# A change to a kernel

A Trainium2 kernel in raw Bass. Each change is traced through the code before it is run; then its result is given, and at the end why.

## The inputs

From the reference program:

~~~python
D_MODEL = 1024
BATCH = 1
SEQ = 256
DEPTH = 2
GRID_W = 64
CTX_LEN = 256
HEAD_DIM = 64
ATTN_WIDTH = D_MODEL // 2
N_Q_HEADS = ATTN_WIDTH // HEAD_DIM
N_KV_HEADS = N_Q_HEADS // 4
GQA_GROUP = N_Q_HEADS // N_KV_HEADS
KV_WIDTH = N_KV_HEADS * HEAD_DIM
POOL_WINDOWS = (2, 4, 8, 16)
N_POOL_GROUPS = len(POOL_WINDOWS)
POOL_WIDTH = D_MODEL // 4
POOL_GROUP = POOL_WIDTH // N_POOL_GROUPS
N_FOURIER_GROUPS = 4
FOURIER_WIDTH = D_MODEL // 4
FOURIER_GROUP = FOURIER_WIDTH // N_FOURIER_GROUPS
MIX_WIDTH = ATTN_WIDTH + POOL_WIDTH + FOURIER_WIDTH
Q_END = ATTN_WIDTH
K_END = Q_END + KV_WIDTH
KV_END = K_END + KV_WIDTH
POOL_END = KV_END + POOL_WIDTH
IN_WIDTH = POOL_END + FOURIER_WIDTH
D_FF = -(-8 * D_MODEL // (3 * 256)) * 256
Q_BLOCK = 128
ROPE_THETA = 10000.0
EPS = 1e-6
CONV_WIDTH = 512
CONV_K = 31
N_HEADS = 8
QK_DIM = 64
V_DIM = 2 * QK_DIM
ATTN_WIDTH_2 = N_HEADS * V_DIM
QK_COLS = N_HEADS * 2 * QK_DIM
D_FF_2 = 4 * D_MODEL
ROPE_BASE = 10000.0
CONV_OFF = 0
def setup_inputs(seed=0):
    out = dict(first_inputs(seed))
    for name, value in second_inputs(seed + 1).items():
        if name != "x":
            out[name + "_2"] = value
    return out
def setup_inputs(seed=0):
    import zlib
    import numpy as np
    out = dict(_drawn_inputs(seed))
    spreads = {}
    factors = {'b_ada': 2.813,
     'g_mix': 5.12,
     'g_ffn': 3.017,
     'q_gain': 8.0,
     'k_gain': 8.0,
     'pool_scale': 7.207,
     'norm1_g_2': 8.0,
     'b_gate_2': 64.0,
     'q_norm_g_2': 28.929,
     'k_norm_g_2': 25.067,
     'lam_q_2': 3.752,
     'lam_k_2': 3.771,
     'attn_norm_g_2': 64.0,
     'b_dw_2': 64.0,
     'conv_ln_g_2': 64.0,
     'conv_ln_b_2': 64.0,
     'norm2_g_2': 6.733}
    for name, (base, spread) in spreads.items():
        noise = np.random.default_rng([zlib.crc32(name.encode()), seed]).standard_normal(out[name].shape)
        drawn = base * np.exp(spread * noise) if base else spread * noise
        out[name] = __import__('jax').numpy.asarray(drawn.astype(out[name].dtype))
    for name, factor in factors.items():
        out[name] = (out[name] * factor).astype(out[name].dtype)
    return out
~~~

## The kernel

This version passes the check below. Parts that the changes do not touch are left out, as marked.

~~~python
from contextlib import ExitStack
import numpy as np
import concourse.bass as bass
from concourse import mybir
P = 128
F32 = mybir.dt.float32
F32R = mybir.dt.float32r
ALU = mybir.AluOpType
ACT = mybir.ActivationFunctionType
AX_X = mybir.AxisListType.X
D = 1024
KD = D // P
NX = 256
NT = 512
HD = 64
# ... lines 16 to 22 left out
PPAD = 8
# ... lines 24 to 27 left out
ADA_BANKS = 3
# ... lines 29 to 31 left out
    by_k = False
    def __init__(self, kind=None, i=None, number=None, layer=None, src=None, k0=None, nk=None, n=None, role=None, m=None,
                 gain=None, func=None, dst=None, dst_free=None, other=None, free=None, gate=None, wk0=None, tile=None,
                 k=None, ready=None, mat=None, q=None, slot=None, slot_free=None, norm_done=None, block=None, item=None,
                 bank=None, half=None, which=None, stream=None, what=None, idx=None, h=None, j=None, glu=None, ev=None,
                 first=None, qslot=None, kslot=None, vslot=None, c0=None, keys=None, steps=None, units=None,
                 blocks=None, place=None, total=None, psum=None, sq=None, r=None, made=None,
                 ox=None, todo=None):
        self.kind, self.i, self.number, self.layer, self.src, self.k0 = kind, i, number, layer, src, k0
        self.nk, self.n, self.role, self.m, self.gain, self.func = nk, n, role, m, gain, func
        self.dst, self.dst_free, self.other, self.free, self.gate, self.wk0 = dst, dst_free, other, free, gate, wk0
        self.tile, self.k, self.ready, self.mat, self.q, self.slot = tile, k, ready, mat, q, slot
        self.slot_free, self.norm_done, self.block, self.item, self.bank, self.half = slot_free, norm_done, block, item, bank, half
        self.which, self.stream, self.what, self.idx, self.h, self.j = which, stream, what, idx, h, j
        self.glu, self.ev, self.first, self.qslot, self.kslot, self.vslot = glu, ev, first, qslot, kslot, vslot
        self.c0, self.keys, self.steps, self.units, self.blocks, self.place = c0, keys, steps, units, blocks, place
        self.todo = todo
        self.total, self.psum, self.sq, self.r, self.made, self.ox = total, psum, sq, r, made, ox
# ... lines 50 to 52 left out
    for layer in range(LAYERS):
        first = layer < 2
# ... lines 55 to 64 left out
def plan():
# ... lines 66 to 68 left out
    last = {}
    used = {}
    def signal(name, n=1):
        c[name] = c.get(name, 0) + n
        return name, c[name]
# ... lines 74 to 77 left out
        before = last.get((resource, slot))
        last[resource, slot] = release
        return slot, before
    def use_aux(s):
        s.aux_value = signal("aux_read")[1]
        s.aux_free = ("aux_read", s.aux_value - 1)
        s.rd = after("aux_read")
    def step(kind, **kw):
        s = Step(kind=kind, i=counts.get(kind, 0), **kw)
        counts[kind] = s.i + 1
        steps.append(s)
        return s
# ... lines 90 to 105 left out
        s.mix = signal("mix_ready", n)
    def qk_block(layer, mat, m, n, gain, sq="sq"):
        s = wb(layer, mat, m, "act", 0, KD, n, "q", gain=gain, sq=sq)
        s.sq_free = last.get((sq, 0))
        s.qg, s.qg_free = take("qg", 2, None)
        return s
    def rstd(k, n, ready, mat="ones", sq="sq", q=None):
        s = step("rstd", k=k, n=n, ready=ready, mat=mat, sq=sq, q=q)
        use_aux(s)
        s.y_free = last.get(("y", 0))
        s.ms_free = after("rstd_done")
        if q:
            s.block = q.layer // 2
            s.turned = signal("turn_ready")
            s.pt, s.pt_free = take("pt", 2 if s.block == 0 else 1, signal("turn_read"))
        return s
    def newton(r):
        s = step("newton", r=r, n=r.n)
        r.done = signal("rstd_done")
        last[r.sq, 0] = r.done
        return r
# ... lines 127 to 147 left out
    def turn_probs(item):
        s = step("T", item=item)
        s.pt = []
        for h in range(2 if item.first else 1):
            ev = signal("pt_read")
            pt, free = take("pt", 2 if item.first else 1, ev)
# ... lines 154 to 156 left out
        item.pt = s.pt
# ... lines 158 to 188 left out
    before = None
# ... lines 190 to 194 left out
        before = None
# ... lines 196 to 198 left out
        s.pt, s.pt_free = take("pt", 2 if made.layer < 2 else 1, s.ev)
        last[src, 0] = s.ev
        return s
    def ada(layer, bank, half, k, psum="sc"):
        s = step("ada", layer=layer, bank=bank, half=half, k=k, psum=psum)
        s.used = signal("ada_used")
        raw.append(("ada", s))
        if (half, k) == (0, 0):
            s.sc_free = last.get(("sc", 0)) if psum == "sc" else last.get(("pt", 1))
        if (half, k) == (1, KD - 1):
            s.mods = signal("mods_read")
            last[("sc", 0) if psum == "sc" else ("pt", 1)] = s.mods
            signal("mods_ready")
        return s
    def ada_list(layer, banks=range(ADA_BANKS)):
        return [(layer, b, h, k) for b in banks for h in range(2) for k in range(KD)]
# ... lines 215 to 223 left out
    def norm(layer, which, n, fill=(), r=None):
        r = r or newton(rstd(D, n, after("square_added")))
        for f in fill:
            f()
        s = step("nx", layer=layer, which=which, n=n, norm_done=r.done)
        s.act_free = ("wb_done", len(blocks))
        s.x0 = c.get("xn_ready", 0)
        signal("xn_ready", KD)
        s.h0 = c.get("xh_ready", 0)
        signal("xh_ready", KD)
        s.a0 = c.get("act_ready", 0)
        signal("act_ready", KD)
        last["y", 0] = after("act_ready")
        s.mods = ("mods_ready", layer * ADA_BANKS + (1 if which == 1 else 3))
        return s
    def resid(layer, mat, m, k0, nk, n, gate, squares=False, **kw):
# ... lines 240 to 251 left out
    def ffn(layer, n, fill, next_n):
        first = layer < 2
        todo = []
        groups = hidden_groups(layer)
        state = {}
# ... lines 257 to 279 left out
        def down(g, m):
            def go():
                k0 = groups[g][0]
# ... lines 283 to 300 left out
        spread(todo[2:], [lambda a=a: ada(*a) for a in fill])
    def q_items(first, qslot, kslot, vslot, tile, context, ready):
        out = []
        for stream in range(2 if context else 1):
            for qt in range(2):
                c0 = stream * NX + qt * P
                keys = (NX, NT) if stream else (0, NT)
# ... lines 308 to 317 stand in the diff
        held = {}
        def block(name, *args):
            def go():
                held[name] = qk_block(layer, *args) if name[0] in "kq" else w(*args[:-1], **args[-1])
# ... lines 322 to 326 left out
        def finish(name, dst, slot):
# ... lines 328 to 353 left out
        made = {}
# ... lines 355 to 399 left out
        for t in range(4):
            its = q_items(True, t % 2, 0, 0, t, both, (held["k", "done"], held["q%d" % t, "done"], held["vt"]))
            rest = work[t * per:(t + 1) * per]
            if t < 3:
                name = "q%d" % (t + 1)
                q = [block(name, "w_q", t + 1, n, "qg"), turn_norm(name), finish(name, "qT", (t + 1) % 2)]
# ... lines 406 to 408 left out
        last["kT", 0] = after("scores_done")
        last["v", 0] = after("pv_done")
        for m in range(KD):
# ... lines 412 to 421 stand in the diff
        tap_value = [0] * 4
        def conv_taps(count):
            todo = []
            for _ in range(count):
# ... lines 426 to 429 left out
                tap_value[t] = signal("tap_done")[1]
                todo.append((t, taps_done[t], before_it))
                taps_done[t] += 1
            if todo:
                step("tap", todo=todo, n=n, layer=layer, glu=[g.rel for g in glu])
        for t in range(4):
            g = w("w_cg", t, n, "sg", func=ACT.Sigmoid)
            g.qg, g.qg_free = take("sgl", 2, None)
            a = w("w_ca", t, n, "glu", other=g, free=last.get(("cz", 0)))
            if t == 0:
                together(g, a)
            last["sgl", g.qg] = a.rel
# ... lines 442 to 457 stand in the diff
            s.h0 = c.get("ln_h", 0)
# ... lines 459 to 472 stand in the diff
                held["k", h] = qk_block(layer, "w_k", h, NT, "kg", sq="sqo")
            def v_block():
                held["v", h] = w("w_v", h, NT, "v", dst="vf", dst_free=last.get(("vf", 0)))
            def q_block():
                held["q", h] = qk_block(layer, "w_q", h, n, "qg")
            def k_norm():
                held["k", h] = qk_norm(held["k", h])
            def q_norm():
# ... lines 481 to 485 left out
            def q_done():
                held["qr", h] = qk_finish(held["q", h], "qT", h % 2, last.get(("qT", h % 2)))
            return [q_block, k_block, q_norm, q_done, v_block, k_norm, k_done, v_turn]
        def out_norm(h):
            def square():
                s = step("osq", n=n, slot=h % 2)
                s.ready = held["o", h]
                s.sq_free = last.get(("sq", 0))
                s.done = signal("o_squared")
                held["os", h] = s.done
            def total():
                held["or", h] = rstd(P, n, held["os", h])
            def scale():
                r = newton(held["or", h])
                s = step("ox", n=n, h=h, norm_done=r.done, layer=layer, slot=h % 2)
                s.x = signal("ox_ready")
                s.hi = signal("ox_hi")
                last["y", 0] = s.x
                s.mix_free = None if h < 4 else ("wb_done", state["yconv_end"])
                held["ox", h] = s
            def low():
                s = step("oxlo", ox=held["ox", h])
                finish_mix(s)
                last["o", h % 2] = s.mix
# ... lines 510 to 516 stand in the diff
        for f in head_work(0):
# ... lines 518 to 525 stand in the diff
                it.oslot = h % 2
            def mark(h=h):
                held["o", h - 1] = after("o_ready")
            q_block, k_block, q_norm, q_done, v_block, k_norm, k_done, v_turn = head_work(h + 1) if h < 7 else [lambda: None] * 8
            square, total, scale, low = out_norm(h - 1) if h else [lambda: None] * 4
            mark = mark if h else lambda: None
            if both:
                groups = [[q_block], [], [mark, q_norm, q_done, k_block], [square], [k_norm, k_done, v_block],
                          [total, v_turn], [scale], [low]]
# ... lines 535 to 550 stand in the diff
            attend(its, [lambda g=g: [f() for f in g] for g in groups])
            last["kT", h % 2] = after("scores_done")
# ... lines 553 to 562 stand in the diff
        s.h0 = c.get("xh_ready", 0)
        signal("xh_ready", KD)
        s.a0 = c.get("act_ready", 0)
        signal("act_ready", KD)
        last["cz", 0] = after("act_ready")
        for m in range(KD):
# ... lines 569 to 575 stand in the diff
        norm_square(m, NT, None)
    r = rstd(D, NT, after("square_added"))
    for a in ada_list(0, [0])[8:]:
        ada(*a)
    newton(r)
# ... lines 581 to 589 stand in the diff
    stream, w_at = [], 0
    marks = {id(x): entry for entry in raw for x in [entry[1]]}
    extra = [e for e in raw if e[0] == "ctx2"]
    seen_wb = [s for s in steps if s.kind == "wb"]
    def split_upto(n):
        nonlocal w_at
        while w_at < min(n, len(blocks)):
            stream.append(("w", w_at))
# ... lines 598 to 621 left out
PLAN = plan()
def build(nc, xin, ctx2, vec, cvec, lamv, wsmall, const, stream, out):
# ... lines 624 to 626 left out
    with ExitStack() as ctx:
# ... lines 628 to 635 left out
        mix_lo = sb("mix_lo", [P, KD, NT], F32R)
# ... lines 637 to 649 left out
        stage = sb("stage", [P, 5248])
# ... lines 651 to 654 left out
        qg = sb("qg", [P, 2, NT])
        sq = sb("sq", [P, NT])
        ms = sb("ms", [P, NT])
        rs = sb("rs", [P, NT])
# ... lines 659 to 669 left out
        aux = bank("aux")
# ... lines 671 to 674 left out
        ident, ones, heads = part(P), part(P), part(P)
        swap = [part(P), part(P)]
        rope_c, rope_s = [part(NX), None], [part(NX), None]
        rope_c[1], rope_s[1] = part(NX), part(NX)
        dft = part(2 * 2 * NX).rearrange("p (j n) -> p j n", j=2)
        chan_c, chan_s = part(HD), part(HD)
        inv = part(2 * NX).rearrange("p (i t) -> p i t", i=2)
# ... lines 682 to 687 stand in the diff
        p_out = stage[:, 1088:2112].rearrange("p (i n) -> p i n", i=2)
        f_in = stage[:, 2112:2624]
        f_tok = stage[:, 2624:3136].rearrange("p (t n) -> p t n", t=4)
        f_dft = stage[:, 3136:4160].rearrange("p (c n) -> p c n", c=2)
        p_sum = [stage[:, 4160:4704].rearrange("p (s n) -> p s n", s=2),
                 stage[:, 4704:5248].rearrange("p (s n) -> p s n", s=2)]
# ... lines 694 to 699 stand in the diff
            a = VEC[layer, name][0] + j
            return vecs[:, a:a + n]
        names = """wb_done out_act out_dve hi_ready lo_ready ada_used mods_read mods_ready square_done square_added
            aux_ready aux_read guess_ready rstd_done xn_ready xh_ready act_ready qk_ready windows_done pt_ready pt_read
            scores_done max_ready score_exp p_ready pv_done mix_ready lin_hi hid_hi relu_done tap_done o_ready
            o_squared ox_ready ox_hi ln_sum ln_sq ln_x ln_h s_done ln_done vec_in cond_in x_in const_in ctx2_in small_in stored
            silu_ready turn_ready turn_read dve_seq act_seq pool_seq bank_zero lam_ready sum_exp""".split()
        S = {n: ctx.enter_context(nc.semaphore(n)) for n in names}
        landed = [ctx.enter_context(nc.semaphore(f"landed{j}")) for j in range(RAW)]
        block = ctx.enter_context(nc.Block())
        def wait(eng, what):
            if what is not None and what[1] > 0:
                eng.wait_ge(S[what[0]], what[1])
# ... lines 713 to 718 left out
        def _(sp):
# ... lines 720 to 724 left out
            for kind, what in plan_.units:
                if kind == "ctx2":
                    wait(sp, what)
                    sp.dma_start(x[:, :, NX:NT], ctx2).then_inc(S["ctx2_in"], 16)
# ... lines 729 to 751 left out
        def _(pe):
# ... lines 753 to 757 left out
            for s in steps:
                if s.kind == "lam":
                    pe.wait_ge(S["const_in"], 16)
                    pe.wait_ge(S["lam_ready"], 1)
                    nc.tensor.matmul(pvb[:, 0:4], ones[0:HD, :], lam_prod[:, :], start=True, stop=True).then_inc(S["lam_ready"], 1)
                elif s.kind == "ada":
# ... lines 764 to 771 left out
                    for q in range(4):
                        ins = nc.tensor.matmul(ada_bank[32 * q:32 * q + 2, s.half * NX:(s.half + 1) * NX],
                                               cv[:, s.layer // 2, s.k, :], u[:, q], start=(s.k == 0), stop=(s.k == KD - 1))
                    ins.then_inc(S["ada_used"], 1)
                elif s.kind == "wb" and (s.mate is None or s.number < s.mate.number):
# ... lines 777 to 783 left out
                    for k in range(s.nk):
# ... lines 785 to 787 left out
                        for g in group:
                            assert g.n <= s.n and g.nk == s.nk
                            ps = outb[g.out][:, 0:g.n]
                            wl = w_lo[:, g.number % HL, k * P:(k + 1) * P]
                            wh = w_hi[:, g.number % HL, k * P:(k + 1) * P]
                            nc.tensor.matmul(ps, wl, xh, start=(k == 0), stop=False)
                            nc.tensor.matmul(ps, wh, xl, start=False, stop=False)
                            ins = nc.tensor.matmul(ps, wh, xh, start=False, stop=(k == s.nk - 1))
                            if k == s.nk - 1:
                                ins.then_inc(S["wb_done"], 1)
                elif s.kind == "rstd":
# ... lines 799 to 805 stand in the diff
                        nc.tensor.matmul(ptb[s.pt][:, 0:NX], swap[s.block], qg[:, s.q.qg, 0:NX], start=True, stop=True)\
                            .then_inc(S["turn_ready"], 1)
                elif s.kind == "tt":
                    src = vf if s.src == "vf" else f_in
                    wait(pe, s.ready)
                    wait(pe, s.pt_free)
                    for t in range(s.n // P):
                        ins = nc.tensor.transpose(ptb[s.pt][:, t * P:(t + 1) * P], src[:, t * P:(t + 1) * P], ident)
                    ins.then_inc(S["pt_ready"], 1)
                elif s.kind == "dft":
                    wait(pe, s.ready)
                    wait(pe, s.aux_free)
                    for j in range(2):
                        ins = nc.tensor.matmul(aux[:, :], f_tok[:, 2 * s.stream + j, :], dft[:, j, :], start=(j == 0), stop=(j == 1))
                    ins.then_inc(S["aux_ready"], 1)
                elif s.kind == "dfc":
                    wait(pe, s.ready)
                    wait(pe, s.aux_free)
                    for g in range(2):
                        rows = slice(HD * g, HD * g + HD)
                        nc.tensor.matmul(aux[rows, 0:s.n], chan_c[rows, :], f_dft[rows, 0, 0:s.n], start=True, stop=False)
                        ins = nc.tensor.matmul(aux[rows, 0:s.n], chan_s[rows, :], f_dft[rows, 1, 0:s.n], start=False, stop=True)
                    ins.then_inc(S["aux_ready"], 1)
                elif s.kind == "lin":
# ... lines 830 to 835 left out
                    for g in range(2):
                        rows = slice(HD * g, HD * g + HD)
                        ins = nc.tensor.matmul(aux[rows, 0:s.n], small[rows, w_at, :], src[rows], start=True, stop=True)
                    ins.then_inc(S["aux_ready"], 1)
                elif s.kind == "S":
# ... lines 841 to 845 left out
                    for h in range(2):
                        rows = slice(HD * h, HD * h + HD)
                        ins = nc.tensor.matmul(scb[h][:, 0:b - a], q_t[rows, it.qslot, it.c0:it.c0 + P],
                                               k_t[rows, it.kslot, a:b], start=True, stop=True)
                    ins.then_inc(S["scores_done"], 1)
                elif s.kind == "T":
# ... lines 852 to 854 left out
                    for h, t in enumerate(s.pt):
                        wait(pe, t.free)
                        for k in range((b - a) // P):
                            ins = nc.tensor.transpose(ptb[t.bank][:, k * P:(k + 1) * P], e_t[:, 2 * it.e + h, k * P:(k + 1) * P], ident)
                        ins.then_inc(S["pt_ready"], 1)
                elif s.kind == "PV":
                    it = s.item
                    a, b = it.keys
                    nk = (b - a) // P
                    wait(pe, it.ready[2])
                    wait(pe, s.pv_free)
                    for h, t in enumerate(it.pt):
                        wait(pe, t.ev)
                        rows = slice(HD * h, HD * h + HD) if it.first else slice(0, P)
                        for k in range(nk):
                            ins = nc.tensor.matmul(pvb[rows, 0:P], v_t[:, it.vslot, a // P + k, rows], p_t[:, t.slot, k, :],
                                                   start=(k == 0), stop=(k == nk - 1))
                    ins.then_inc(S["pv_done"], 1)
# ... lines 873 to 879 stand in the diff
            tables = [None]
            def exp_tables():
                if tables[0] != "exp":
                    nc.scalar.preload_act_table_set("natural_log_exp_and_others")
                    tables[0] = "exp"
            def link(ins):
                chain[0] += 1
                ins.then_inc(S["act_seq"], 1)
# ... lines 888 to 906 left out
            for s in steps:
# ... lines 908 to 913 left out
                elif s.kind == "wb":
                    split_hi(s.number + AHEAD)
                    hidden_hi()
                    ps = outb[s.out][:, 0:s.n]
                    if s.role == "q":
# ... lines 919 to 925 stand in the diff
                        act.wait_ge(S["wb_done"], s.number + 1)
                        dst = vf if s.dst == "vf" else f_in
                        nc.scalar.copy(dst[:, 0:s.n], ps).then_inc(S["out_act"], 1)
                    elif s.role == "pool":
                        wait(act, s.dst_free)
                        act.wait_ge(S["wb_done"], s.number + 1)
                        nc.scalar.copy(p_in[:, s.m, 0:s.n // NX, PPAD:PPAD + NX],
                                       ps.rearrange("p (s n) -> p s n", n=NX)).then_inc(S["out_act"], 1)
                    elif s.role == "sg":
                        wait(act, s.qg_free)
                        act.wait_ge(S["wb_done"], s.number + 1)
                        tables[0] = None
                        nc.scalar.activation(e_t[:, s.qg, 0:s.n], ps, s.func).then_inc(S["out_act"], 1)
                    elif s.role == "sig":
                        wait(act, s.qg_free)
# ... lines 941 to 946 left out
                    elif s.role == "sqr":
                        wait(act, s.sg_free)
                        act.wait_ge(S["wb_done"], s.number + 1)
                        nc.scalar.activation(e_t[:, s.sg, 0:s.n], ps, ACT.Relu).then_inc(S["relu_done"], 1)
                        held.append(s)
                elif s.kind == "nacc":
# ... lines 953 to 958 left out
                    if s.m:
                        wait(act, s.qg_free)
                        nc.scalar.activation(qg[:, s.qg, 0:s.n], x[:, s.m, 0:s.n], ACT.Square).then_inc(S["square_done"], 1)
                    else:
                        wait(act, s.sq_free)
                        nc.scalar.activation(sq[:, 0:s.n], x[:, s.m, 0:s.n], ACT.Square).then_inc(S["square_done"], 1)
                elif s.kind == "rstd":
# ... lines 966 to 968 left out
                    act.wait_ge(S["aux_ready"], s.aux_value)
                    ln = nc.scalar.activation(rs[:, 0:s.n], aux[:, 0:s.n], ACT.Ln, scale=1.0 / s.k, bias=eps[:, 0:1])
                    ln.then_inc(S["ln_done"], 1)
                    nc.scalar.activation(ms[:, 0:s.n], aux[:, 0:s.n], ACT.Identity, scale=1.0 / s.k, bias=eps[:, 0:1])\
# ... lines 973 to 979 stand in the diff
                    c1 = 0 if s.which == 1 else 24
                    for m in range(KD):
                        act.wait_ge(S["xn_ready"], s.x0 + m + 1)
                        t = e_t[:, m % 2, :]
                        for h in halves(s.n):
                            cols = slice(h * NX, (h + 1) * NX)
                            ins = nc.scalar.activation(t[:, cols], t[:, cols], ACT.Identity,
                                                       scale=mods[:, s.layer, c1 + 8 + m, h:h + 1],
# ... lines 988 to 992 left out
                elif s.kind == "tt":
                    dst = v_t[:, s.slot[1], :, :] if s.slot[0] == "v" else f_tok
# ... lines 995 to 997 left out
                    nc.scalar.copy(dst[:, 0:nt, :], ptb[s.pt][:, 0:s.n].rearrange("p (t n) -> p t n", n=P)).then_inc(S["pt_read"], 1)
                elif s.kind == "lin":
                    act.wait_ge(S["aux_read"], s.aux_value)
                    nc.scalar.copy(mix_hi[:, s.tile, 0:s.n], vf[:, 0:s.n]).then_inc(S["lin_hi"], 1)
                elif s.kind == "E":
# ... lines 1003 to 1007 left out
                    for h in range(2):
                        ins = nc.scalar.activation(e_t[:, 2 * it.e + h, 0:n], scb[h][:, 0:n], ACT.Exp, scale=HD ** -0.5,
                                                   bias=smax[:, it.e, h:h + 1], accum_out=ssum[:, it.e, h:h + 1])
                    ins.then_inc(S["score_exp"], 1)
# ... lines 1012 to 1019 left out
                elif s.kind == "O" and s.item.first:
# ... lines 1021 to 1023 left out
                elif s.kind == "osq":
                    wait(act, s.ready)
                    wait(act, s.sq_free)
                    nc.scalar.activation(sq[:, 0:s.n], o_rows[s.slot][:, 0:s.n], ACT.Square).then_inc(S["o_squared"], 1)
                elif s.kind == "ox":
# ... lines 1029 to 1044 stand in the diff
                elif s.kind == "merge":
                    wait(act, s.s_done)
                    wait(act, s.act_free)
                    for m in range(KD):
                        nc.scalar.copy(act_hi[:, m, 0:s.n], merged[:, m, 0:s.n]).then_inc(S["xh_ready"], 1)
        @block.gpsimd
        def _(pool):
            chain = [0]
            def link(ins):
                chain[0] += 1
                ins.then_inc(S["pool_seq"], 1)
                pool.wait_ge(S["pool_seq"], chain[0])
            for s in steps:
# ... lines 1058 to 1062 left out
                for i in range(2):
# ... lines 1064 to 1071 left out
                    for g, t in enumerate((top, bottom)):
                        rows = slice(HD * g, HD * g + HD)
                        for h in range(ns):
                            dst = p_out[rows, i, h * NX:(h + 1) * NX]
                            link(nc.gpsimd.tensor_tensor(dst, t[rows, h, PPAD:PPAD + NX], inv[rows, i, :], ALU.mult))
                            ins = nc.gpsimd.tensor_tensor(dst, dst, u[rows, h, PPAD:PPAD + NX], ALU.subtract)
                            if (i, g, h) == (1, 1, ns - 1):
                                ins.then_inc(S["windows_done"], 1)
# ... lines 1080 to 1082 left out
        def _(dve):
            chain = [0]
            held = []
            def link(ins):
                chain[0] += 1
                ins.then_inc(S["dve_seq"], 1)
# ... lines 1089 to 1110 left out
            for s in steps:
# ... lines 1112 to 1135 left out
                elif s.kind == "wb":
                    ps = outb[s.out][:, 0:s.n]
# ... lines 1138 to 1148 left out
                    elif s.role == "sqr":
                        dve.wait_ge(S["relu_done"], s.relu[1])
                        wait(dve, s.hf_free)
                        nc.vector.tensor_tensor(e_t[:, 2 + s.hf, 0:s.n], e_t[:, s.sg, 0:s.n], ps, ALU.mult).then_inc(S["out_dve"], 1)
# ... lines 1153 to 1155 left out
                    elif s.role == "glu":
# ... lines 1157 to 1161 left out
                        nc.vector.tensor_tensor(z_pad[:, s.m, 0:s.n // NX, PAD:PAD + NX],
                                                e_t[:, s.other.qg, 0:s.n].rearrange("p (s n) -> p s n", n=NX),
                                                ps.rearrange("p (s n) -> p s n", n=NX), ALU.mult).then_inc(S["out_dve"], 1)
                    elif s.role == "resid":
                        wait(dve, s.mods)
                        dve.wait_ge(S["wb_done"], s.number + 1)
                        for h in halves(s.n):
                            cols = slice(h * NX, (h + 1) * NX)
                            ins = nc.vector.scalar_tensor_tensor(
                                out=x[:, s.m, cols], in0=ps[:, cols], scalar=mods[:, s.layer, s.gate + s.m, h:h + 1],
                                in1=x[:, s.m, cols], op0=ALU.mult, op1=ALU.add)
                        ins.then_inc(S["out_dve"], 1)
                    elif s.role == "yconv":
                        dve.wait_ge(S["out_act"], s.other.rel[1])
                        dve.wait_ge(S["wb_done"], s.number + 1)
                        nc.vector.tensor_tensor(merged[:, s.m, 0:s.n], qg[:, s.other.qg, 0:s.n], ps, ALU.mult).then_inc(S["out_dve"], 1)
                    elif s.role == "yattn":
# ... lines 1179 to 1183 left out
                        nc.vector.tensor_tensor(t, qg[:, s.other.qg, 0:s.n], ps, ALU.mult).then_inc(S["out_dve"], 1)
                        dve.wait_ge(S["out_dve"], s.rel[1])
                        nc.vector.tensor_tensor(merged[:, s.m, 0:s.n], merged[:, s.m, 0:s.n], t, ALU.add).then_inc(S["s_done"], 1)
                elif s.kind == "nacc" and s.m:
                    dve.wait_ge(S["square_done"], s.sq_done[1])
                    if s.acc[1] > 1:
                        dve.wait_ge(S["square_added"], s.acc[1] - 1)
                    nc.vector.tensor_tensor(sq[:, 0:s.n], sq[:, 0:s.n], qg[:, s.qg, 0:s.n], ALU.add).then_inc(S["square_added"], 1)
                elif s.kind == "rstd":
                    if s.q:
# ... lines 1194 to 1200 stand in the diff
                elif s.kind == "nx":
                    dve.wait_ge(S["rstd_done"], s.norm_done[1])
                    def xn(m):
                        nc.vector.tensor_tensor(e_t[:, m % 2, 0:s.n], x[:, m, 0:s.n], rs[:, 0:s.n], ALU.mult).then_inc(S["xn_ready"], 1)
# ... lines 1205 to 1219 left out
                elif s.kind == "rope":
# ... lines 1221 to 1223 left out
                    dst = (q_t if s.dst == "qT" else k_t)[:, s.slot, 0:s.n]
                    nc.vector.tensor_tensor(dst, g[:, 0:s.n], rs[:, 0:s.n], ALU.mult).then_inc(S["qk_ready"], 1)
                elif s.kind == "dft":
                    dve.wait_ge(S["aux_ready"], s.aux_value)
                    nc.vector.tensor_copy(f_dft[:, :, s.stream * NX:(s.stream + 1) * NX],
                                          aux[:, :].rearrange("p (c n) -> p c n", c=2)).then_inc(S["aux_read"], 1)
                elif s.kind == "dfc":
                    dve.wait_ge(S["aux_ready"], s.aux_value)
                    nc.vector.tensor_copy(f_chan[:, 0:s.n], aux[:, 0:s.n]).then_inc(S["aux_read"], 1)
                elif s.kind == "lin":
                    dve.wait_ge(S["aux_ready"], s.aux_value)
                    wait(dve, s.hf_free)
                    if s.what == "w_pool":
                        nc.vector.tensor_scalar(vf[:, 0:s.n], aux[:, 0:s.n], col(s.layer, "pscale", s.idx), None, ALU.mult)\
                            .then_inc(S["aux_read"], 1)
                    else:
                        nc.vector.tensor_copy(vf[:, 0:s.n], aux[:, 0:s.n]).then_inc(S["aux_read"], 1)
                elif s.kind == "linlo":
                    made = s.made
                    dve.wait_ge(S["lin_hi"], made.hi[1])
                    nc.vector.tensor_tensor(mix_lo[:, made.tile, 0:made.n], vf[:, 0:made.n], mix_hi[:, made.tile, 0:made.n].bitcast(F32),
                                            ALU.subtract).then_inc(S["mix_ready"], 1)
                elif s.kind == "S":
# ... lines 1247 to 1249 left out
                    for h in range(2):
                        ins = nc.vector.reduce_max(smax[:, it.e, h:h + 1], scb[h][:, 0:n], AX_X)
                    link(ins)
                    nc.vector.tensor_scalar(smax[:, it.e, :], smax[:, it.e, :], -(HD ** -0.5), None, ALU.mult).then_inc(S["max_ready"], 1)
                elif s.kind == "N":
# ... lines 1255 to 1260 left out
                    if it.first:
                        nc.vector.tensor_scalar(p0, p0, rec[:, 0:1], None, ALU.mult)
                        nc.vector.tensor_scalar(p1, p1, rec[:, 1:2], None, ALU.mult).then_inc(S["p_ready"], 1)
# ... lines 1264 to 1267 left out
                elif s.kind == "O":
# ... lines 1269 to 1271 left out
                    if it.first:
                        dve.wait_ge(S["lin_hi"], s.hi[1])
                        nc.vector.tensor_tensor(mix_lo[:, it.tile, cols], pvb[:, 0:P], mix_hi[:, it.tile, cols].bitcast(F32),
                                                ALU.subtract).then_inc(S["mix_ready"], 1)
# ... lines 1276 to 1278 left out
                elif s.kind == "ox":
                    dve.wait_ge(S["rstd_done"], s.norm_done[1])
                    o = o_rows[s.slot][:, 0:s.n]
                    nc.vector.tensor_tensor(o, o, rs[:, 0:s.n], ALU.mult).then_inc(S["ox_ready"], 1)
                elif s.kind == "oxlo":
                    made = s.ox
                    dve.wait_ge(S["ox_hi"], made.hi[1])
                    n = made.n
                    nc.vector.scalar_tensor_tensor(out=mix_lo[:, made.h, 0:n], in0=o_rows[made.slot][:, 0:n], scalar=col(made.layer, "og"),
                                                   in1=mix_hi[:, made.h, 0:n].bitcast(F32), op0=ALU.mult, op1=ALU.subtract)\
                        .then_inc(S["mix_ready"], 1)
                elif s.kind == "tap":
                    for t, j, before in s.todo:
                        n = s.n // NX
                        src = z_pad[:, t, 0:n, j:j + NX]
                        dst = z_sum[:, t, 0:s.n].rearrange("p (s n) -> p s n", n=NX)
                        w = col(s.layer, "w_dw", t * CONV_K + j)
                        if j == 0:
                            wait(dve, s.glu[t])
                            nc.vector.tensor_scalar(dst, src, w, col(s.layer, "b_dw", t), ALU.mult, ALU.add).then_inc(S["tap_done"], 1)
                        else:
                            dve.wait_ge(S["tap_done"], before)
                            nc.vector.scalar_tensor_tensor(out=dst, in0=src, scalar=w, in1=dst, op0=ALU.mult, op1=ALU.add)\
# ... lines 1302 to 1336 stand in the diff
                elif s.kind == "merge":
                    for m in range(KD):
                        dve.wait_ge(S["xh_ready"], s.h0 + m + 1)
                        nc.vector.tensor_tensor(act_lo[:, m, 0:s.n], merged[:, m, 0:s.n], act_hi[:, m, 0:s.n].bitcast(F32),
                                                ALU.subtract).then_inc(S["act_ready"], 1)
def weight_block(inputs, layer_of, mat, m, k0, nk):
    first = layer_of < 2
# ... lines 1344 to 1350 left out
        elif mat in ("w_k", "w_v", "w_pl", "w_fr"):
# ... lines 1352 to 1365 left out
        if mat in at:
# ... lines 1367 to 1373 left out
def pack_stream(inputs):
    layer_of = {s.number: s.layer for s in PLAN.steps if s.kind == "wb"}
    parts = []
    for kind, what in PLAN.units:
        if kind == "w":
            mat, m, k0, nk = PLAN.blocks[what]
# ... lines 1380 to 1386 left out
def constants():
# ... lines 1388 to 1405 left out
    both = np.concatenate([np.cos(turn), np.sin(turn)], axis=1)
# ... lines 1407 to 1409 left out
    scale = 1 / np.sqrt(NX * HD)
# ... lines 1411 to 1415 left out
    parts.append(np.repeat(counts, HD, axis=0).reshape(2, P, NX).transpose(1, 0, 2).reshape(P, -1))
# ... lines 1417 to 1422 left out
    for layer in range(LAYERS):
# ... lines 1424 to 1429 left out
            put(layer, "qg", np.tile(inputs["q_gain"][i], 2)[:, None])
# ... lines 1431 to 1436 left out
            put(layer, "qg", np.tile(inputs["q_norm_g_2"][i], 2)[:, None])
# ... lines 1438 to 1472 left out
~~~

## The check

Each version is built for the chip and then run in the instruction-level simulator with its race detector on. The run must end, and the outputs must be finite and agree with the reference within bounds. A version can fail by a data race, a semaphore race, a deadlock, NaN or inf, wrong values, a read of memory that it has not written, or a refusal by the build. The simulator fills memory that was never written with NaN and refuses most reads of bytes that still belong to an earlier tile. The race detector takes semaphore waits and drains, with what follows from them, as order. Queue order serves between TensorE's matmuls and transposes, except in the row-tile case below; on another engine it does not order a compute instruction's write after an earlier compute instruction's read, whatever the distance. It also counts as data races, when nothing orders them, two engines on one PSUM bank and 32-partition quadrant, reads included; two matmuls from different row tiles of one tiling mode into one bank and quadrant; and two Pool instructions in which different Q7 cores both read or both write the same 16 partitions, the cores being counted from each operand's start partition. A wait on an engine's compute instruction covers its earlier compute instructions. Most reads of SBUF or PSUM bytes last written under another tensor's name are refused, padding included.

## Change 1, to the kernel above

~~~diff
--- before.py
+++ after.py
@@ -308,10 +308,10 @@
                 out.append(Step(first=first, qslot=qslot, kslot=kslot, vslot=vslot, tile=tile, c0=c0,
                                            keys=keys, ready=ready))
         return out
-    def layer_first(layer, ada_head=(), gap=(), r=None):
+    def layer_first(layer, ada_head=(), gap=(), r=None, first=()):
         both = layer == 0
         n = NT if both else NX
-        norm(layer, 1, NT, r=r)
+        norm(layer, 1, NT, [lambda a=a: ada(*a) for a in first], r)
         if not both:
             raw.append(("ctx2", ("act_ready", c["act_ready"])))
         w = lambda mat, m, n, role, **kw: wb(layer, mat, m, "act", 0, KD, n, role, **kw)
@@ -412,10 +412,10 @@
             s = resid(layer, "w_out", m, 0, KD, n, 16)
             norm_square(m, n, s.rel)
         norm(layer, 2, n, [lambda a=a: ada(*a) for a in gap])
-    def layer_second(layer, ada_head=()):
+    def layer_second(layer, ada_head=(), first=(), gap=()):
         both = layer == 2
         n = NT if both else NX
-        norm(layer, 1, NT)
+        norm(layer, 1, NT, [lambda a=a: ada(*a, psum="pt") for a in first])
         w = lambda mat, m, n, role, **kw: wb(layer, mat, m, "act", 0, KD, n, role, **kw)
         glu = []
         taps_done = [0] * 4
@@ -442,16 +442,23 @@
             glu.append(a)
             conv_taps(8)
         state = {}
-        def conv_norm():
+        def conv_mean():
             s = step("lnm", n=n, layer=layer)
-            s.sq_free = last.get(("sq", 0))
             s.sum = signal("ln_sum")
             s.taps = after("tap_done")
             use_aux(s)
+            state["mean"] = s
+        def conv_centre():
+            s = step("lnc", n=n, made=state["mean"])
             s.sqs = signal("ln_sq", 4)
-            s.vs = signal("ln_sum")
-            s.qg_free = [last.get(("qg", 0)), last.get(("qg", 1))]
-            r = newton(rstd(512, n, s.vs))
+            state["centred"] = s
+        def conv_squares():
+            s = step("lnv", n=n, made=state["centred"])
+            state["var"] = signal("ln_sum")
+        def conv_rstd():
+            state["r"] = rstd(512, n, state["var"], sq="z")
+        def conv_scale():
+            r = newton(state["r"])
             s = step("lnx", n=n, layer=layer, norm_done=r.done)
             s.x0 = c.get("ln_x", 0)
             signal("ln_x", 4)
@@ -459,14 +466,16 @@
             signal("ln_h", 4)
             finish_mix(s, 4)
             last["y", 0] = s.mix
-            last["qg", 0] = last["qg", 1] = s.mix
-        def gated(mat, gate_tile, m, k0, nk, role):
-            g = w("w_gt", gate_tile, n, "sig", tile=gate_tile)
+        def gate(tile):
+            g = w("w_gt", tile, n, "sig", tile=tile)
             g.qg, g.qg_free = take("qg", 2, None)
+            return g
+        def product(g, mat, m, k0, nk, role):
             y = wb(layer, mat, m, "mix", k0, nk, n, role, other=g)
             if role == "yattn":
                 y.done = signal("s_done")
             last["qg", g.qg] = y.rel
+            return y
         held = {}
         def head_work(h):
             def k_block():
@@ -510,7 +519,7 @@
             return [square, total, scale, low]
         def gated_conv(m):
             def go():
-                gated("w_conv_out", m, m, 4, 4, "yconv")
+                product(gate(m), "w_conv_out", m, 4, 4, "yconv")
                 state["yconv_end"] = len(blocks)
             return go
         ada_left = [lambda a=a: ada(*a, psum="pt") for a in ada_head]
@@ -518,8 +527,6 @@
             f()
             conv_taps(4)
         for h in range(8):
-            if h == 4:
-                conv_norm()
             its = q_items(False, h % 2, h % 2, h % 2, h, both, (held["kr", h].done, held["qr", h].done, held["vt", h].ev))
             for it in its:
                 it.layer = layer
@@ -535,16 +542,25 @@
             else:
                 groups = [[q_block], [k_block, q_norm, q_done], [mark, k_norm, k_done, square, v_block],
                           [total, v_turn, scale, low]]
+            if h == 3:
+                groups[-2].append(conv_mean)
+                groups[-1].append(conv_centre)
             if h == 4:
+                if both:
+                    groups[0].append(conv_squares)
+                    groups[1] += [conv_rstd, conv_scale]
+                else:
+                    groups[0].append(conv_squares)
+                    groups[1] = [conv_rstd, k_block, conv_scale, q_norm, q_done]
                 late = groups[-4:] if both else groups[-2:]
                 for m in range(KD):
                     late[m * len(late) // KD].append(gated_conv(m))
-            ada_now = ada_left[:12]
+            ada_now = ada_left[:8]
             ada_left = ada_left[len(ada_now):]
             for j, g in enumerate(groups):
-                if h < 4:
+                if h < 4 and conv_mean not in g and conv_centre not in g:
                     left = 4 * CONV_K - sum(taps_done)
-                    slots = (4 - h) * len(groups)
+                    slots = (4 - h) * len(groups) - 2
                     g.append(lambda now=-(-left // slots): conv_taps(now))
                 a, b = j * len(ada_now) // len(groups), (j + 1) * len(ada_now) // len(groups)
                 g += ada_now[a:b]
@@ -553,10 +569,18 @@
             last["v", h % 2] = ("pv_done", c.get("pv_done", 0) + 1)
         attend_last()
         held["o", 7] = after("o_ready")
-        for f in out_norm(7):
-            f()
+        square, total, scale, low = out_norm(7)
+        square()
+        gates = [gate(KD)]
+        total()
+        gates.append(gate(KD + 1))
+        scale()
+        low()
         for m in range(KD):
-            gated("w_attn_out", KD + m, m, 0, KD, "yattn")
+            if m > 1:
+                gates.append(gate(KD + m))
+            y = product(gates[m], "w_attn_out", m, 0, KD, "yattn")
+            y.by_k = m == 0
         s = step("merge", n=n)
         s.act_free = ("wb_done", len(blocks))
         s.s_done = after("s_done")
@@ -569,7 +593,7 @@
             s = wb(layer, "w_out2", m, "act", 0, KD, n, "resid", gate=16)
             s.mods = ("mods_ready", layer * ADA_BANKS + 2)
             norm_square(m, n, s.rel)
-        norm(layer, 2, n)
+        norm(layer, 2, n, [lambda a=a: ada(*a, psum="pt") for a in gap])
     for a in ada_list(0, [0])[:8]:
         ada(*a)
     for m in range(KD):
@@ -581,9 +605,9 @@
     step("lam")
     layer_first(0, [lambda a=a: ada(*a) for a in ada_list(0, [1, 2])], ada_list(1)[:8], r)
     ffn(0, NT, ada_list(1)[8:], NT)
-    layer_first(1, gap=ada_list(2)[:8])
-    ffn(1, NX, ada_list(2)[8:], NT)
-    layer_second(2, ada_list(3))
+    layer_first(1, [lambda a=a: ada(*a) for a in ada_list(2)[8:16]], ada_list(2)[16:24], first=ada_list(2)[:8])
+    ffn(1, NX, ada_list(2)[24:], NT)
+    layer_second(2, ada_list(3)[8:40], first=ada_list(3)[:8], gap=ada_list(3)[40:])
     ffn(2, NT, [], NT)
     layer_second(3)
     ffn(3, NX, [], 0)
@@ -682,6 +706,7 @@
         row = NX + 2 * PAD
         z_pad = stage[:, 0:8 * row].rearrange("p (t s n) -> p t s n", t=4, s=2)
         z_sum = stage[:, 8 * row:8 * row + 4 * NT].rearrange("p (t n) -> p t n", t=4)
+        z_sq = stage[:, 0:4 * NT].rearrange("p (t n) -> p t n", t=4)
         merged = stage[:, 0:KD * NT].rearrange("p (m n) -> p m n", m=KD)
         prow = NX + 2 * PPAD
         p_in = stage[:, 0:4 * prow].rearrange("p (i s n) -> p i s n", i=2, s=2)
@@ -694,6 +719,7 @@
         f_chan = o_t
         spare = dft.rearrange("p j n -> p (j n)")
         sq_o = spare[:, 0:NT]
+        squares_of = {"sq": sq, "sqo": sq_o, "z": z_sq[:, 0, :]}
         o_rows = [o_t[:, :], spare[:, NT:2 * NT]]
         ada_turn = stage[:, 4336:4848]
         def col(layer, name, j=0, n=1):
@@ -799,7 +825,7 @@
                     wait(pe, s.ready)
                     wait(pe, s.aux_free)
                     m = heads if s.mat == "heads" else ones
-                    squares = sq if s.sq == "sq" else sq_o
+                    squares = squares_of[s.sq]
                     nc.tensor.matmul(aux[:, 0:s.n], m, squares[:, 0:s.n], start=True, stop=True).then_inc(S["aux_ready"], 1)
                     if s.q:
                         wait(pe, s.pt_free)
@@ -873,7 +899,7 @@
                 elif s.kind == "lnm":
                     pe.wait_ge(S["ln_sum"], s.sum[1])
                     wait(pe, s.aux_free)
-                    nc.tensor.matmul(aux[:, 0:s.n], ones, sq[:, 0:s.n], start=True, stop=True).then_inc(S["aux_ready"], 1)
+                    nc.tensor.matmul(aux[:, 0:s.n], ones, z_sq[:, 0, 0:s.n], start=True, stop=True).then_inc(S["aux_ready"], 1)
         @block.scalar
         def _(act):
             chain = [0]
@@ -919,7 +945,7 @@
                         wait(act, s.sq_free)
                         wait(act, s.qg_free)
                         act.wait_ge(S["wb_done"], s.number + 1)
-                        nc.scalar.activation((sq if s.sq == "sq" else sq_o)[:, 0:s.n], ps, ACT.Square)
+                        nc.scalar.activation(squares_of[s.sq][:, 0:s.n], ps, ACT.Square)
                         nc.scalar.activation(qg[:, s.qg, 0:s.n], ps, ACT.Copy, scale=col(s.layer, s.gain)).then_inc(S["out_act"], 1)
                     elif s.role == "v":
                         wait(act, s.dst_free)
@@ -973,7 +999,7 @@
                         .then_inc(S["aux_read"], 1)
                     act.wait_ge(S["ln_done"], s.i + 1)
                     link(nc.scalar.activation(rs[:, 0:s.n], rs[:, 0:s.n], ACT.Exp, scale=-0.5))
-                    squares = sq if s.sq == "sq" else sq_o
+                    squares = squares_of[s.sq]
                     nc.scalar.activation(squares[:, 0:s.n], rs[:, 0:s.n], ACT.Square).then_inc(S["guess_ready"], 1)
                 elif s.kind == "nx":
                     wait(act, s.mods)
@@ -1029,16 +1055,14 @@
                     act.wait_ge(S["ox_ready"], s.x[1])
                     wait(act, s.mix_free)
                     nc.scalar.activation(mix_hi[:, s.h, 0:s.n], o_rows[s.slot][:, 0:s.n], ACT.Copy, scale=col(s.layer, "og")).then_inc(S["ox_hi"], 1)
-                elif s.kind == "lnm":
-                    act.wait_ge(S["aux_read"], s.aux_value)
-                    for f in s.qg_free:
-                        wait(act, f)
-                    for t, dst in enumerate((sq, qg[:, 0, :], qg[:, 1, :], ms)):
-                        nc.scalar.activation(dst[:, 0:s.n], z_sum[:, t, 0:s.n], ACT.Square).then_inc(S["ln_sq"], 1)
+                elif s.kind == "lnc":
+                    act.wait_ge(S["aux_read"], s.made.aux_value)
+                    for t in range(4):
+                        nc.scalar.activation(z_sq[:, t, 0:s.n], z_sum[:, t, 0:s.n], ACT.Square).then_inc(S["ln_sq"], 1)
                 elif s.kind == "lnx":
                     for t in range(4):
                         act.wait_ge(S["ln_x"], s.x0 + t + 1)
-                        b = qg[:, t % 2, 0:s.n]
+                        b = z_sq[:, t, 0:s.n]
                         tables[0] = None
                         link(nc.scalar.activation(b, b, ACT.Silu, scale=col(s.layer, "ln_g", t), bias=col(s.layer, "ln_b", t)))
                         nc.scalar.copy(mix_hi[:, 4 + t, 0:s.n], b).then_inc(S["ln_h"], 1)
@@ -1194,7 +1218,7 @@
                         dve.wait_ge(S["turn_ready"], s.turned[1])
                         nc.vector.tensor_tensor(turn[:, :], rope_s[s.block], ptb[s.pt][:, 0:NX], ALU.mult).then_inc(S["turn_read"], 1)
                 elif s.kind == "newton":
-                    a, b, r = ms[:, 0:s.n], (sq if s.r.sq == "sq" else sq_o)[:, 0:s.n], rs[:, 0:s.n]
+                    a, b, r = ms[:, 0:s.n], squares_of[s.r.sq][:, 0:s.n], rs[:, 0:s.n]
                     dve.wait_ge(S["guess_ready"], s.r.i + 1)
                     link(nc.vector.scalar_tensor_tensor(out=b, in0=a, scalar=-0.5, in1=b, op0=ALU.mult, op1=ALU.mult))
                     nc.vector.scalar_tensor_tensor(out=r, in0=b, scalar=1.5, in1=r, op0=ALU.add, op1=ALU.mult).then_inc(S["rstd_done"], 1)
@@ -1302,35 +1326,36 @@
                                 .then_inc(S["tap_done"], 1)
                 elif s.kind == "lnm":
                     z = [z_sum[:, t, 0:s.n] for t in range(4)]
-                    a = sq[:, 0:s.n]
+                    a = z_sq[:, 0, 0:s.n]
                     dve.wait_ge(S["tap_done"], s.taps[1])
-                    wait(dve, s.sq_free)
                     link(nc.vector.tensor_tensor(a, z[0], z[1], ALU.add))
                     link(nc.vector.tensor_tensor(a, a, z[2], ALU.add))
                     nc.vector.tensor_tensor(a, a, z[3], ALU.add).then_inc(S["ln_sum"], 1)
-                    dve.wait_ge(S["aux_ready"], s.aux_value)
+                elif s.kind == "lnc":
+                    dve.wait_ge(S["aux_ready"], s.made.aux_value)
                     for t in range(4):
-                        ins = nc.vector.scalar_tensor_tensor(out=z[t], in0=aux[:, 0:s.n], scalar=-1.0 / 512, in1=z[t],
+                        z = z_sum[:, t, 0:s.n]
+                        ins = nc.vector.scalar_tensor_tensor(out=z, in0=aux[:, 0:s.n], scalar=-1.0 / 512, in1=z,
                                                              op0=ALU.mult, op1=ALU.add)
                     ins.then_inc(S["aux_read"], 1)
-                    for t, b in ((1, qg[:, 0, 0:s.n]), (2, qg[:, 1, 0:s.n]), (3, ms[:, 0:s.n])):
-                        dve.wait_ge(S["ln_sq"], s.sqs[1] - 3 + t)
-                        ins = nc.vector.tensor_tensor(a, a, b, ALU.add)
+                elif s.kind == "lnv":
+                    a = z_sq[:, 0, 0:s.n]
+                    for t in range(1, 4):
+                        dve.wait_ge(S["ln_sq"], s.made.sqs[1] - 3 + t)
+                        ins = nc.vector.tensor_tensor(a, a, z_sq[:, t, 0:s.n], ALU.add)
                         if t < 3:
                             link(ins)
                     ins.then_inc(S["ln_sum"], 1)
                 elif s.kind == "lnx":
                     dve.wait_ge(S["rstd_done"], s.norm_done[1])
                     def zn(t):
-                        nc.vector.tensor_tensor(qg[:, t % 2, 0:s.n], z_sum[:, t, 0:s.n], rs[:, 0:s.n], ALU.mult).then_inc(S["ln_x"], 1)
+                        nc.vector.tensor_tensor(z_sq[:, t, 0:s.n], z_sum[:, t, 0:s.n], rs[:, 0:s.n], ALU.mult).then_inc(S["ln_x"], 1)
                     def zlo(t):
                         dve.wait_ge(S["ln_h"], s.h0 + t + 1)
-                        nc.vector.tensor_tensor(mix_lo[:, 4 + t, 0:s.n], qg[:, t % 2, 0:s.n],
+                        nc.vector.tensor_tensor(mix_lo[:, 4 + t, 0:s.n], z_sq[:, t, 0:s.n],
                                                 mix_hi[:, 4 + t, 0:s.n].bitcast(F32), ALU.subtract).then_inc(S["mix_ready"], 1)
                     zn(0)
                     for t in range(1, 4):
-                        if t > 1:
-                            dve.wait_ge(S["mix_ready"], s.mix[1] - 5 + t)
                         zn(t)
                         zlo(t - 1)
                     zlo(3)
~~~

### Trace

1. Hunks in order.
- `layer_first` and `layer_second` gain `first`, and `layer_second` gains `gap`: ada steps move into the fill of `norm`, on the `sc` bank or `pt` slot 1.
- `conv_norm` splits into five closures: `lnm`, `lnc`, `lnv`, an `rstd` on `"z"`, and newton with `lnx`. They touch aux, `ln_sum`, `ln_sq`, `aux_read`.
- `gated` splits into `gate` and `product`, on the `qg` slots.
- Head 3 gains `conv_mean` and `conv_centre`; head 4 gains the rest. The tap quota and the ada slice change.
- The tail hoists two gates into `out_norm(7)` and sets `by_k` on the first product.
- Ada slices per layer change.
- `z_sq = stage[:, 0:4 * NT]` and `squares_of` are new. The PE, ACT and DVE branches follow.

2. Ada slices. Layer 1 opens `ada_list(2)[:8]`, bank 0 half 0, and `[8:16]` completes half 1, where `mods_read` is signalled; `[16:24]` opens bank 1 in the gap and the ffn takes `[24:]`. Layer 2 takes `[:8]`, then 32 at 8 per head, then `[40:]`: 48 in all. Does `pt` slot 1 clash with turns in layers 2 and 3? `take("pt", 2 if s.block == 0 else 1, ...)` keeps those to slot 0. The ada eviction lines are left out; no fault appears in the printed ones.

3. Space and layout of `z_sq`. `ada_turn` begins at 4336, which matches `8*row + 2048` with row 286, so `z_pad` is 0:2288, `z_sum` 2288:4336, and `z_sq` 0:2048. `z_sq` is disjoint from `z_sum` and lies over `z_pad`. Every view is of `stage`, so no tensor name changes.

4. Are all taps finished before `lnm` overwrites `z_pad`? There are 124 taps. Four `conv_taps(8)` and eight `conv_taps(4)` request 64, leaving about 60. At h = 3 `slots = len(groups) - 2`, exactly the number of groups that get taps, all before the second-last group; the ceiling covers the remainder. `s.taps = after("tap_done")` then names the full count, and DVE waits on it. The overlay is ordered.

5. Bytes of `z_sq` afterwards. `lnm` writes tile 0, PE reads it, DVE `lnc` waits `aux_ready`, ACT `lnc` waits `aux_read` and then overwrites it: ordered transitively. Both use `z_sum` through `aux_read`, whose increment on t = 3 covers the earlier three writes. `lnv` waits `ln_sq` values `sqs-2`, `sqs-1`, `sqs`, and the last covers all. `rstd` on `"z"` waits `ln_sum`, ACT squares into tile 0 after `aux_ready`, and newton follows `guess_ready`. `zn(t)` waits `rstd_done`, behind every earlier DVE read. Each tile now has its own buffer, so the dropped `mix_ready` wait guarded a reuse that is gone. The removed `sq_free` and `qg_free` waits guarded buffers no longer touched.

6. Aux ownership across the split. Formerly `lnm` took aux and released it in the same DVE step. Now `use_aux` is in `conv_mean`, but the release is in `lnc`: `ins.then_inc(S["aux_read"], 1)`. Does another aux user stand between them?

Layer 2 (`both`, eight groups): group 6 is `[scale, conv_mean]`, group 7 `[low, conv_centre]`. `total` and `scale` come before `conv_mean`, and `low` uses no aux. The window is clear as far as printed.

Layer 3 (`both = layer == 2` is false, four groups): the list is `[[q_block], [k_block, q_norm, q_done], [mark, k_norm, k_done, square, v_block], [total, v_turn, scale, low]]`. With h = 3, group 2 ends in `conv_mean`, and group 3 becomes `[total, v_turn, scale, low, conv_centre]`. `total` is `rstd(P, n, held["os", h])`, which calls `use_aux`, and it is real since h - 1 = 2. So an aux user does stand inside.

7. Run the values for layer 3, h = 3. Let `conv_mean` get `aux_value = V`. Then `total` gets `V+1` with `aux_free = ("aux_read", V)`.
- PE: the `lnm` matmul raises `aux_ready` to V. The `rstd` step reaches `wait(pe, s.aux_free)`, needing `aux_read >= V`.
- The only increment that can bring V is DVE's in `lnc`; ACT's for this `rstd` comes after its own matmul.
- DVE order by `steps`: `lnm`, then newton (called in `scale`), `ox`, `oxlo`, and only then `lnc`. Newton does `dve.wait_ge(S["guess_ready"], s.r.i + 1)`.
- ACT raises that `guess_ready` in the `rstd` step, after `act.wait_ge(S["aux_ready"], s.aux_value)`, that is V+1, which PE has not produced.

The ring: PE waits for DVE `lnc`, DVE stands in newton waiting for ACT, ACT waits for PE.

8. Can something break the ring? `[f() for f in g]` runs closures in order, and `step` appends in call order. Each engine walks `steps` in that order, and a wait blocks its stream. DVE's printed `rstd` branch only works for `s.q`, which is None here. `aux_read` is a running count, and `after("aux_read")` values already include V. The body of `attend` is left out, but the printed list fixes `conv_mean` before `total` and `scale` before `conv_centre`. Nothing breaks it.

9. Head 4, layer 3: `groups[1] = [conv_rstd, k_block, conv_scale, q_norm, q_done]`. `conv_rstd` takes aux and ACT releases it within its own step, so this placement holds. `rs` is consumed by newton and `lnx` before `q_norm`.

10. Tail. `gate(KD)` and `gate(KD+1)` take the two `qg` slots; `gate(KD+2)` comes after `product` 0 set `last["qg", g.qg]`, so the reuse waits on `y.rel`. `merged` over `z_sq` is written by yconv after its matmul, which reads the mix tiles that `zlo` finishes; no lasting overlap is seen. How `by_k` gates the PE is in lines left out.

11. Weighing: steps 2 to 5, 9 and 10 give no printed fault. Step 7 is a cycle on every schedule, in the fourth layer at head 3: `aux_read` reaches V only behind a newton that needs aux first. The forecast is that the run stops there, with PE, ACT and DVE waiting on each other.

Verdict before the run: it deadlocks (chance of passing: 4 in 100).

### Result

The version deadlocked.

~~~text
DeadlockException: Deadlock detected!
simulate(): machine quiescent with 21 timeline(s) still parked — deadlock:
  core 0 I-1118: parked on SemWait { wait: SyncWait { sync_type: semaphore, id: 104, ant_name: Some("lo_ready"), wait_mode: sem_ge_imm, wait_value: Some(335), wait_reg: None }, receive_overhead_ns: 0 }
  core 0 I-12551: parked on SemWait { wait: SyncWait { sync_type: semaphore, id: 111, ant_name: Some("aux_read"), wait_mode: sem_ge_imm, wait_value: Some(74), wait_reg: None }, receive_overhead_ns: 29 }
  core 0 I-19119: parked on SemWait { wait: SyncWait { sync_type: semaphore, id: 110, ant_name: Some("aux_ready"), wait_mode: sem_ge_imm, wait_value: Some(75), wait_reg: None }, receive_overhead_ns: 8 }
  core 0 I-24196: parked on SemWait { wait: SyncWait { sync_type: semaphore, id: 112, ant_name: Some("guess_ready"), wait_mode: sem_ge_imm, wait_value: Some(55), wait_reg: None }, receive_overhead_ns: 7 }
[cut]
~~~

## Trying a fix

Step 7 found it. With V = 74, PE's `rstd` awaits `aux_read` 74, ACT awaits `aux_ready` 75, and DVE's newton awaits `guess_ready` 55, ahead of `lnc`. The message is cut; `lo_ready` 335 is likely downstream. Layer 3's `total` must precede `conv_mean`, as in layer 2.

~~~diff
--- before.py
+++ after.py
@@ -544,4 +544,6 @@
                           [total, v_turn, scale, low]]
             if h == 3:
+                if not both:
+                    groups[-2].append(groups[-1].pop(0))
                 groups[-2].append(conv_mean)
                 groups[-1].append(conv_centre)
~~~

`total` now takes `aux_value` 74, which ACT releases itself, and `lnm` takes 75, which DVE releases in `lnc` after newton; no printed aux user stands between. `square` still precedes `total`, and the tap quota is unchanged because `conv_mean` stays in its group. Layer 2 already ran the same order. The remaining risk is a fault hidden later in layer 3, whose head 4 list differs, or in left-out lines. Chance of passing: 86 in 100.

The patched version passed the check.

The run confirms the cure: with `total` ahead of `conv_mean`, no printed `aux` user stands between the halves, and the patched version, not run on a chip, passes. It gives up the old place of `total`, now one group earlier in layer 3. "Must precede" is too strict: `total` may come after `conv_centre`, or even between the halves, provided that nothing ahead of `lnc` on DVE waits, directly or through another engine, for that `rstd`. Layer 2 ran only partly the same order: `total` precedes `conv_mean` in both, but layer 2 also has `scale` ahead of `conv_mean`, while the patched layer 3 has `scale` between the halves. That `lo_ready` waits downstream was a guess at left-out lines. No hunk is proven alone.

## Why change 1 failed

The deciding rule is the code's: `s.aux_free = ("aux_read", s.aux_value - 1)`, with each engine walking `steps` in order, so every `aux` user waits for the release of the one before it. In the original passing kernel one `lnm` step took and released `aux`, so nothing came between.

A chip would be harmed likewise: these are semaphore waits that nothing can meet, which the Trainium skill's page on debugging hangs lists as a cause of hangs. Not run there.

The trace in hindsight. Steps 6 and 7 decided it, and they hold. Step 2 rested in part on the left-out ada lines, step 8 on the left-out body of `attend`, and step 10 on the left-out `by_k` lines. The patched version differs only in where `total` stands in head 3 of layer 3, so its pass shows no fault that the check catches in the ada slices, the `z_sq` overlay or the hoisted gates.

To carry over. When a step that takes and releases a shared bank is split in two, list, for each variant of the schedule, every step issued between the halves that takes the same bank, and check that the in-order engine that releases the bank does not wait, ahead of the release, for anything that depends on such a step.
